# A change to a kernel

A Trainium2 kernel in raw Bass. Each change is traced through the code before it is run; then its result is given, and at the end why.

## The inputs

From the reference program:

~~~python
D_MODEL = 2048
BATCH = 1
SEQ = 1024
DEPTH = 1
HEAD_DIM = 128
N_HEADS = D_MODEL // HEAD_DIM
SB_HEADS = N_HEADS // 2
DSA_HEADS = N_HEADS - SB_HEADS
DSA_KV_HEADS = 2
D_SB = SB_HEADS * HEAD_DIM
D_DSA = DSA_HEADS * HEAD_DIM
D_KV = DSA_KV_HEADS * HEAD_DIM
D_MIX = D_SB + D_DSA
IDX_HEADS = 16
IDX_DIM = 64
TOPK_MAX = 256
ROPE_THETA = 500000.0
ROPE_FRACTION_DIV = 4
Q_BLOCK = 128
EPS = 1e-6
D_IN = 4 * D_SB + 2 * D_DSA + 2 * D_KV + IDX_HEADS * IDX_DIM + IDX_DIM + IDX_HEADS
kernel_name = "hybrid_stickbreak_dsa_block"
_drawn_inputs = setup_inputs
def setup_inputs(seed: int = 0) -> dict:
    key = jax.random.key(seed)
    ks = jax.random.split(key, 8)
    x = jax.random.normal(ks[0], (BATCH, SEQ, D_MODEL), jnp.float32)
    positions = jnp.broadcast_to(jnp.arange(SEQ, dtype=jnp.int32)[None], (BATCH, SEQ))
    norm_g = 1.0 + 0.02 * jax.random.normal(ks[1], (DEPTH, D_MODEL), jnp.float32)
    w_in = jax.random.normal(ks[2], (DEPTH, D_MODEL, D_IN), jnp.float32) * D_MODEL ** -0.5
    sb_out_g = 1.0 + 0.02 * jax.random.normal(ks[3], (DEPTH, D_SB), jnp.float32)
    dsa_out_g = 1.0 + 0.02 * jax.random.normal(ks[4], (DEPTH, D_DSA), jnp.float32)
    w_out = jax.random.normal(ks[5], (DEPTH, D_MIX, D_MODEL), jnp.float32) * D_MIX ** -0.5
    final_g = 1.0 + 0.02 * jax.random.normal(ks[6], (D_MODEL,), jnp.float32)
    return {"x": x, "positions": positions, "norm_g": norm_g, "w_in": w_in,
            "sb_out_g": sb_out_g, "dsa_out_g": dsa_out_g, "w_out": w_out,
            "final_g": final_g}
def setup_inputs(seed=0):
    import zlib
    import numpy as np
    out = dict(_drawn_inputs(seed))
    spreads = {}
    factors = {}
    for name, (base, spread) in spreads.items():
        noise = np.random.default_rng([zlib.crc32(name.encode()), seed]).standard_normal(out[name].shape)
        drawn = base * np.exp(spread * noise) if base else spread * noise
        out[name] = __import__('jax').numpy.asarray(drawn.astype(out[name].dtype))
    for name, factor in factors.items():
        out[name] = (out[name] * factor).astype(out[name].dtype)
    return out
~~~

## The kernel

This version passes the check below. Parts that the changes do not touch are left out, as marked.

~~~python
from contextlib import ExitStack
import numpy as np
import concourse.bass as bass
from concourse import mybir
F32 = mybir.dt.float32
F32R = mybir.dt.float32r
BF16 = mybir.dt.bfloat16
I32 = mybir.dt.int32
ALU = mybir.AluOpType
ACT = mybir.ActivationFunctionType
AX = mybir.AxisListType
ds = bass.ds
P = 128
SEQ = 1024
D_MODEL = 2048
# ... lines 16 to 24 left out
EPS = 1e-6
KT = D_MODEL // P
ST = SEQ // P
HALF = SEQ // 2
# ... lines 29 to 65 left out
def normalise(nc, sem, x, norm_g, ident_d, y_hi, y_lo):
    with ExitStack() as ctx:
        sb = lambda name, shape, dt=F32: ctx.enter_context(nc.sbuf_tensor(name, shape, dt))
        x_sb = [sb(f"x_sb{b}", [P, D_MODEL]) for b in range(2)]
        y_sb = [sb(f"y_sb{b}", [P, D_MODEL]) for b in range(2)]
        g_sb = sb("g_sb", [P, D_MODEL])
        squares = sb("squares", [P, D_MODEL], BF16)
        sumsq = sb("sumsq", [P, 2])
        root = sb("root", [P, 2])
        rstd = sb("rstd", [P, 2])
        eps = sb("eps_n", [P, 1])
        ident = sb("ident_n", [P, P])
        turned = [ctx.enter_context(nc.psum_tensor(f"turned{j}", [P, 4, P], F32)) for j in range(4)]
        x_in = [sem("x_in0"), sem("x_in1")]
        g_in, ident_in, eps_set = sem("g_in"), sem("ident_in"), sem("eps_set")
        summed, rooted, inverted, y_made = sem("summed"), sem("rooted"), sem("inverted"), sem("y_made")
        tile_turned, hi_made, lo_made = sem("tile_turned"), sem("hi_made"), sem("lo_made")
        block = ctx.enter_context(nc.Block())
        @block.sync
        def _(sp):
            sp.dma_start(x_sb[0][:], x[0:P, :]).then_inc(x_in[0], 16)
            sp.dma_start(g_sb[:], norm_g.partition_broadcast(P)).then_inc(g_in, 16)
            sp.dma_start(ident[:], ident_d).then_inc(ident_in, 16)
            sp.dma_start(x_sb[1][:], x[P:2 * P, :]).then_inc(x_in[1], 16)
            with sp.Fori(1, ST // 2) as i:
                for b in range(2):
                    sp.wait_ge(y_made, 2 * i + b - 1)
                    sp.dma_start(x_sb[b][:], x[ds((2 * i + b) * P, P), :]).then_inc(x_in[b], 16)
        @block.gpsimd
        def _(pool):
            nc.gpsimd.memset(eps[:], EPS).then_inc(eps_set, 1)
        @block.scalar
        def _(act):
            act.wait_ge(eps_set, 1)
            def root_of_mean(i, b):
                t = 2 * i + b
                act.wait_ge(x_in[b], 16 * (i + 1))
                nc.scalar.activation(squares[:], x_sb[b][:], ACT.Square,
                                     accum_out=sumsq[:, b:b + 1]).then_inc(summed, 1)
                act.wait_ge(summed, t + 1)
                nc.scalar.activation(root[:, b:b + 1], sumsq[:, b:b + 1], ACT.Sqrt, bias=eps[:],
                                     scale=1.0 / D_MODEL).then_inc(rooted, 1)
# ... lines 108 to 122 left out
        def _(dve):
            dve.wait_ge(g_in, 16)
            def make_y(i, b, first):
                t = 2 * i + b
                dve.wait_ge(rooted, t + 1)
                nc.vector.reciprocal(rstd[:, b:b + 1], root[:, b:b + 1]).then_inc(inverted, 1)
# ... lines 129 to 131 left out
                nc.vector.scalar_tensor_tensor(y_sb[b][:], x_sb[b][:], rstd[:, b:b + 1], g_sb[:],
                                               ALU.mult, ALU.mult).then_inc(y_made, 1)
# ... lines 134 to 149 left out
        def _(pe):
            pe.wait_ge(ident_in, 16)
            def turn(i, b, first):
                t = 2 * i + b
                pe.wait_ge(y_made, t + 1)
                for j in range(4):
                    if not first:
                        pe.wait_ge(lo_made, 4 * t + j - 3)
                    for k in range(4):
                        mm = nc.tensor.transpose(turned[j][:, k, :],
                                                 y_sb[b][:, (4 * j + k) * P:(4 * j + k + 1) * P], ident[:])
                    mm.then_inc(tile_turned, 1)
# ... lines 162 to 166 left out
def project(nc, sem, w_in, positions, inv_freq, sin_sign, trig, window, ident_d, y_hi, y_lo, proj, sel_bias):
    with ExitStack() as ctx:
        sb = lambda name, shape, dt=F32: ctx.enter_context(nc.sbuf_tensor(name, shape, dt))
# ... lines 170 to 195 left out
        w_loaded = [sem(f"w_loaded{g}") for g in range(GRAN)]
        hi_made, lo_made = sem("w_hi_made"), sem("w_lo_made")
        g0_used, half_done, evacuated, stored = sem("g0_used"), sem("half_done"), sem("evacuated"), sem("stored")
        prep_in, prep_set, k_step, k_ready = sem("prep_in"), sem("prep_set"), sem("k_step"), sem("k_ready")
        tile_in, q_step, q_ready = sem("tile_in"), sem("q_step"), sem("q_ready")
        iw_turned, iw_ready = sem("iw_turned"), sem("iw_ready")
        scored, relued, summed = sem("scored"), sem("relued"), sem("head_summed")
        pos_in, trig_step, sines, table_out = sem("pos_in"), sem("trig_step"), sem("sines"), sem("table_out")
        rot_in, rot_step, rot_made, rot_stored = sem("rot_in"), sem("rot_step"), sem("rot_made"), sem("rot_stored")
        topk_step, bias_made, bias_stored = sem("topk_step"), sem("bias_made"), sem("bias_stored")
# ... lines 206 to 213 left out
        def _(sp):
# ... lines 215 to 219 left out
            def store_block(n):
                sp.wait_ge(evacuated, 2 * n + 2)
                sp.dma_start(proj[n], stage[:]).then_inc(stored, 16)
            def load_keys():
                sp.wait_ge(stored, 16 * IDX_BLKS)
# ... lines 225 to 235 left out
                for s in range(4):
                    part = slice(32 * s, 32 * s + 32)
                    cols = slice(QUARTER * s, QUARTER * s + QUARTER)
                    sp.dma_start(rot_table[part], trig.rearrange("f p s -> p f s")[ROWS_DSA, :, cols]).then_inc(prep_in, 16)
            def load_tile(u, first):
                q0 = (u + SEL0) * P
                if not first:
                    sp.wait_ge(scored, IDX_HEADS * u)
                    sp.wait_ge(summed, IDX_HEADS * u)
                queries = proj[B_IQ:B_IQ + IDX_BLKS - 1].rearrange("b p s -> p b s")
                sp.dma_start(q_idx[:], queries[:, :, ds(q0, P)]).then_inc(tile_in, 16)
                for half in (0, IDX_DIM):
                    sp.dma_start(q_swap[half:half + NI], queries[half + NI:half + 2 * NI, :, ds(q0, P)]).then_inc(tile_in, 16)
                    sp.dma_start(q_swap[half + NI:half + 2 * NI], queries[half:half + NI, :, ds(q0, P)]).then_inc(tile_in, 16)
                tables = trig.rearrange("f p s -> p f s")
                sp.dma_start(trig_q[0:32], tables[0:32, :, ds(q0, P)]).then_inc(tile_in, 16)
                sp.dma_start(trig_q[ROWS_DSA], tables[96:128, :, ds(q0, P)]).then_inc(tile_in, 16)
                sp.dma_start(trig_q[64:128], tables[64:128, :, ds(q0, P)]).then_inc(tile_in, 16)
                sp.dma_start(iw_t[0:IDX_HEADS, :], proj[B_IK, IDX_DIM:IDX_DIM + IDX_HEADS, ds(q0, P)]).then_inc(tile_in, 16)
                sp.dma_start(causal[:], window[:, ds(SEQ - P - q0, SEQ)]).then_inc(tile_in, 16)
# ... lines 256 to 263 left out
            def store_rotated(u):
                blocks = proj[ds(B_DQ + ROT_PER_TILE * (u - 1), ROT_PER_TILE)].rearrange("b p s -> p b s")
# ... lines 266 to 274 left out
            with sp.Fori(1, TRIG_BLKS + 1) as n:
# ... lines 276 to 280 left out
            with sp.Fori(TRIG_BLKS + 1, IDX_BLKS) as n:
# ... lines 282 to 286 left out
            with sp.Fori(IDX_BLKS + 1, N_SEL0) as n:
                load_block(n)
                store_block(n - 1)
            def selected(u, first):
# ... lines 291 to 298 left out
                with sp.Fori(1, SEL_BLKS) as j:
# ... lines 300 to 304 left out
            with sp.Fori(1, ST - SEL0) as u:
                selected(u, False)
            store_block(NBLK - 1)
            sp.wait_ge(stored, 16 * NBLK)
            sp.wait_ge(bias_stored, 16 * (ST - SEL0))
# ... lines 310 to 319 left out
        def _(act):
# ... lines 321 to 328 left out
            def evacuate(n, s, first=False):
                act.wait_ge(half_done, 2 * n + s + 1)
                if s == 0 and not first:
                    act.wait_ge(stored, 16 * n)
                nc.scalar.activation(stage[:, s * HALF:(s + 1) * HALF], acc[s][:], ACT.Copy).then_inc(evacuated, 1)
# ... lines 334 to 337 left out
            def relu_tile(u, keys, first):
                for h in range(IDX_HEADS):
                    act.wait_ge(scored, IDX_HEADS * u + h + 1)
                    if not (first and h < 2):
                        act.wait_ge(summed, IDX_HEADS * u + h - 1)
# ... lines 343 to 354 left out
            with act.Fori(TRIG_BLKS + 1, N_SEL0) as n:
                split_and_finish(n)
                evacuate(n, 0)
            def selected(u, keys, first):
# ... lines 359 to 364 left out
                with act.Fori(1, SEL_BLKS) as j:
                    split_and_finish(n + j)
                    evacuate(n + j, 0)
            for u0, count, keys in GROUPS:
# ... lines 369 to 371 left out
                with act.Fori(u0, u0 + count) as u:
# ... lines 373 to 375 left out
        def _(dve):
# ... lines 377 to 380 left out
            def trig_tables():
# ... lines 382 to 386 left out
                def part(which):
                    if which == 0:
                        dve.wait_ge(pos_in, 48)
                        link(nc.vector.tensor_copy(pos[:], pos[:].bitcast(I32)))
                        link(nc.vector.tensor_scalar(angle[:], pos[:], freq[:], None, ALU.mult))
                        link(nc.vector.tensor_scalar(turns[:], angle[:], 1.0 / TWO_PI, ROUNDER, ALU.mult, ALU.add))
                        link(nc.vector.tensor_scalar(turns[:], turns[:], ROUNDER, None, ALU.subtract))
                    elif which == 1:
                        for two_pi_part in TWO_PI_PARTS:
                            link(nc.vector.scalar_tensor_tensor(angle[:], turns[:], -two_pi_part, angle[:],
                                                                ALU.mult, ALU.add))
                        link(nc.vector.tensor_scalar(angle[:], angle[:], PI_BELOW, -PI_BELOW, ALU.min, ALU.max))
                    elif which == 2:
                        dve.wait_ge(sines, 2)
                        link(nc.vector.tensor_tensor(pos[:], half_sin[:], half_sin[:], ALU.mult))
                        link(nc.vector.tensor_scalar(pos[:], pos[:], -2.0, 1.0, ALU.mult, ALU.add))
                        nc.vector.tensor_scalar(turns[:], turns[:], sign[:], None, ALU.mult).then_inc(trig_step, 1)
                return part
            def rotate_keys():
                dve.wait_ge(prep_in, 16 * 15)
                nc.vector.tensor_tensor(work[:], work[:], relus[1][:], ALU.mult).then_inc(k_step, 1)
                for h in range(2):
                    rows = slice(IDX_DIM * h, IDX_DIM * h + IDX_DIM)
                    nc.vector.tensor_tensor(k_idx[h][rows, :], k_idx[h][rows, :], relus[0][rows, :],
                                            ALU.mult).then_inc(k_step, 1)
                dve.wait_ge(k_step, 3)
                for h in range(2):
                    rows = slice(IDX_DIM * h, IDX_DIM * h + IDX_DIM)
                    nc.vector.tensor_tensor(k_idx[h][rows, :], k_idx[h][rows, :], work[rows, :],
                                            ALU.add).then_inc(k_ready, 1)
            def rotate_queries(u):
                dve.wait_ge(tile_in, 16 * TILE_DMAS * (u + 1))
                for f, q in ((0, q_idx), (1, q_swap)):
                    table = trig_q[:, f:f + 1, :].broadcast_to([P, IDX_BLKS - 1, P])
                    nc.vector.tensor_tensor(q[:], q[:], table, ALU.mult).then_inc(q_step, 1)
                dve.wait_ge(q_step, 2 * (u + 1))
                nc.vector.tensor_tensor(q_idx[:], q_idx[:], q_swap[:], ALU.add).then_inc(q_ready, 1)
            def rotate_blocks(u):
                dve.wait_ge(rot_in, 16 * 12 * u)
                for f, q in ((0, rot), (1, rot_swap)):
                    table = rot_table[:, f:f + 1, :].broadcast_to([P, ROT_PER_TILE, QUARTER])
                    nc.vector.tensor_tensor(q[:], q[:], table, ALU.mult).then_inc(rot_step, 1)
                dve.wait_ge(rot_step, 2 * u)
                nc.vector.tensor_tensor(rot[:], rot[:], rot_swap[:], ALU.add).then_inc(rot_made, 1)
            def sum_heads(u, keys):
                dve.wait_ge(iw_turned, u + 1)
                nc.vector.tensor_scalar(iw[:], iw_ps[:, 0:IDX_HEADS], IDX_DIM ** -0.5 * IDX_HEADS ** -0.5,
                                        None, ALU.mult).then_inc(iw_ready, 1)
                dve.wait_ge(iw_ready, u + 1)
                for h in range(IDX_HEADS):
                    dve.wait_ge(relued, IDX_HEADS * u + h + 1)
                    if h:
                        dve.wait_ge(summed, IDX_HEADS * u + h)
                    so_far = work if h else causal
                    nc.vector.scalar_tensor_tensor(work[:, 0:keys], relus[h % 2][:, 0:keys], iw[:, h:h + 1],
                                                   so_far[:, 0:keys], ALU.mult, ALU.add).then_inc(summed, 1)
# ... lines 443 to 456 left out
            with dve.Fori(TRIG_BLKS + 1, IDX_BLKS + 1) as n:
# ... lines 458 to 460 left out
            with dve.Fori(IDX_BLKS + 1, N_SEL0) as n:
                lo_part(n, 0)
                lo_part(n, 1)
            def selected(u, keys, first):
# ... lines 465 to 470 left out
                dve.wait_ge(summed, IDX_HEADS * (u + 1))
                lo_part(n, 1)
                rounds(ROUNDS_PER_BLK, keys)
                with dve.Fori(1, SEL_BLKS) as j:
# ... lines 475 to 480 left out
                nc.vector.tensor_scalar(bias_out[:, 0:keys], work[:, 0:keys], 0.5 * TAKEN, MASKED,
                                        ALU.is_gt, ALU.mult).then_inc(bias_made, 1)
            for u0, count, keys in GROUPS:
# ... lines 484 to 486 left out
                with dve.Fori(u0, u0 + count) as u:
                    selected(u, keys, False)
        @block.tensor
        def _(pe):
            def project_block(n, first=False):
                for s in range(2):
                    cols = slice(s * HALF, (s + 1) * HALF)
                    if not first:
                        pe.wait_ge(evacuated, 2 * n + s - 1)
                    for g in range(GRAN):
                        if s == 0:
                            pe.wait_ge(lo_made, 2 * n + g + 1)
                        for k in range(KG):
# ... lines 500 to 504 left out
                            mm = nc.tensor.matmul(acc[s][:], w_lo[g][:, k, :], y_hi[:, kk, cols],
                                                  start=False, stop=kk == KT - 1)
                        if g == 0 and s == 1:
                            mm.then_inc(g0_used, 1)
                    mm.then_inc(half_done, 1)
            def score_tile(u, keys, first):
# ... lines 511 to 516 left out
                for h in range(IDX_HEADS):
                    if not (first and h < 2):
                        pe.wait_ge(relued, IDX_HEADS * u + h - 1)
                    for c in range(0, keys, HALF):
                        mm = nc.tensor.matmul(rel[h % 2][:, c:c + HALF], q_idx[:, h // 2, :],
                                              k_idx[h % 2][:, c:c + HALF], start=True, stop=True)
                    mm.then_inc(scored, 1)
            project_block(0, True)
            with pe.Fori(1, N_SEL0) as n:
                project_block(n)
            def selected(u, keys, first):
                n = N_SEL0 + SEL_BLKS * u
                score_tile(u, keys, first)
                with pe.Fori(0, SEL_BLKS) as j:
                    project_block(n + j)
            for u0, count, keys in GROUPS:
# ... lines 533 to 535 left out
                with pe.Fori(u0, u0 + count) as u:
# ... lines 537 to 539 left out
UNITS = HEADS_PER_PASS * ST
RING = 8
SCALE = HEAD_DIM ** -0.5
CH = HALF // P
def events_of_pass(pe):
    ev = []
    for u in range(UNITS):
        ev.append((u, 1 if pe else 5, "scores", u))
        ev.append((u + 2, 0, "norm", u))
        ev.append((u + LAG, 2, "turn", u))
    for b in range(HEADS_PER_PASS):
        ev.append((ST * b + LAG - 1, 4, "turn_v", b))
        for c in range(2):
            last = ST * b + CH * c + CH - 1
            ev.append((last + LAG + 1, 3 if pe else 6, "values", (b, c)))
            ev.append((last + LAG + 4 - c, 7, "sumsq", (b, c)))
            ev.append((ST * b + ST - 1 + LAG + 5 + 2 * c, 9, "spread", (b, c)))
        ev.append((ST * b + ST - 1 + LAG + 3, 8, "root", b))
# ... lines 558 to 560 left out
def groups_of(kind, arg):
    if kind == "turn_v":
        return [0, CH]
    return [0, CH] if arg % ST >= CH else [0]
# ... lines 565 to 585 left out
def attend(nc, sem, kind_of_heads, b_q, b_k, b_v, b_g, proj, mixed_t, head_g, ident_d, strict_d, window,
# ... lines 587 to 591 left out
    with ExitStack() as ctx:
        sb = lambda name, shape, dt=F32: ctx.enter_context(nc.sbuf_tensor(f"{k_}_{name}", shape, dt))
        ps = lambda name, shape: ctx.enter_context(nc.psum_tensor(f"{k_}_{name}", shape, F32))
        sm = lambda name: sem(f"{k_}_{name}")
# ... lines 596 to 600 left out
        v = [sb(f"v{b}", [P, ST, P]) for b in both]
        w = [sb(f"w{r}", [P, SEQ]) for r in range(RING)]
        stay = [sb(f"stay{r}", [P, SEQ]) for r in range(RING)] if sb_heads else None
        w_t = [sb(f"w_t{c}", [P, ST, HALF]) for c in range(2)]
        o = [sb(f"o{b}", [P, SEQ]) for b in both]
        var = [sb(f"var{b}", [P, ST]) for b in both]
        rstd = [sb(f"rstd{b}", [P, ST]) for b in both]
        newton = sb("newton", [P, ST])
        silu = [sb(f"silu{b}", [P, SEQ]) for b in both]
        squares = [sb(f"squares{c}", [P, HALF]) for c in range(2)]
        ones = sb("ones", [P, 1])
        ident = sb("ident", [P, P])
        g_sb = sb("g", [P, 8])
# ... lines 614 to 616 left out
        else:
            bias = sb("bias", [P, ST, SEQ], BF16)
# ... lines 619 to 624 left out
        pv = ps("pv", [P, HALF])
        ss = ps("ss", [P, HALF])
# ... lines 627 to 634 left out
        pv_done, pv_read, squared, ss_done, ss_read = sm("pv_done"), sm("pv_read"), sm("squared"), sm("ss_done"), sm("ss_read")
        sigmoided, root_step, rooted, gated = sm("sigmoided"), sm("root_step"), sm("rooted"), sm("gated")
        fin_step, mixed, stored = sm("fin_step"), sm("mixed"), [sm(f"stored{b}") for b in both]
        block = ctx.enter_context(nc.Block())
        QKV_DMAS = 3
        CONST_DMAS = 4 if sb_heads else 2 + ST
        def wait(eng, s, value):
            if not (isinstance(value, int) and value <= 0):
# ... lines 643 to 646 left out
        def tiles_in(kind, arg, j0):
            return CH if kind == "turn_v" else min(CH, arg % ST + 1 - j0)
# ... lines 649 to 654 left out
        def copy_group(eng, op, bank, p, kind, arg):
            for j0 in groups_of(kind, arg):
# ... lines 657 to 663 left out
                else:
                    chunk = arg // CH
                    wait(eng, pv_done, 2 * HEADS_PER_PASS * p + chunk - 1)
                    c0 = arg % CH * P
                    dst = w_t[chunk % 2][:, j0:j0 + n, c0:c0 + P]
                op(dst, tr[bank][:, 0:n, :]).then_inc(copied[bank], 1)
        @block.sync
        def _(sp):
            sp.dma_start(ident[:], ident_d).then_inc(consts_in, 16)
            sp.dma_start(g_sb[:], head_g).then_inc(consts_in, 16)
            if sb_heads:
                sp.dma_start(squares[0][:, 0:P], ident_d).then_inc(consts_in, 16)
                sp.dma_start(squares[1][:, 0:P], strict_d).then_inc(consts_in, 16)
            else:
                for i in range(ST):
                    keys = (i + 1) * P
                    if i < SEL0:
                        sp.dma_start(squares[i][:, 0:keys], window[:, SEQ - keys:SEQ]).then_inc(consts_in, 16)
                    else:
                        sp.dma_start(bias[:, i, 0:keys], sel_bias[i - SEL0, :, 0:keys]).then_inc(consts_in, 16)
            def load_head(p, kv, b, first):
                n = HEADS_PER_PASS * p + b
                if not first:
                    sp.wait_ge(scored, UNITS * (p - 1) + ST * (b + 1))
# ... lines 688 to 690 left out
                if not first:
                    sp.wait_ge(mixed, 2 * n - 2)
                    sp.dma_start(mixed_t[n - 2], o[b][:]).then_inc(stored[b], 16)
# ... lines 694 to 698 left out
            if sb_heads:
                with sp.Fori(1, n_pass) as p:
                    load_pass(p, None)
            else:
                load_pass(1, 0)
                with sp.Fori(2, n_pass) as p:
                    load_pass(p, 1)
            for b in both:
                n = HEADS_PER_PASS * n_pass + b
                sp.wait_ge(mixed, 2 * n - 2)
                sp.dma_start(mixed_t[n - 2], o[b][:]).then_inc(stored[b], 16)
            for b in both:
                sp.wait_ge(stored[b], 16 * n_pass)
        def pool_events(pool, events):
            for kind, p, arg in events:
                if kind == "scores" and sb_heads:
                    r, n = arg % RING, (arg % ST + 1) * P
                    pool.wait_ge(scanned, UNITS * p + arg + 1)
                    nc.gpsimd.tensor_tensor(w[r][:, 0:n - 1], w[r][:, 0:n - 1], stay[r][:, 1:n],
                                            ALU.mult).then_inc(w_ready, 1)
                elif kind == "values":
                    b, c = arg
                    no = chunk_no(p, b, c)
                    part = o[b][:, c * HALF:(c + 1) * HALF]
                    pool.wait_ge(pv_read, no + 1)
                    wait(pool, ss_done, no - 1)
                    nc.gpsimd.tensor_tensor(squares[c][:], part, part, ALU.mult).then_inc(squared, 1)
                elif kind == "root":
                    pool.wait_ge(sigmoided, HEADS_PER_PASS * p + arg + 1)
                    nc.gpsimd.tensor_tensor(silu[arg][:], silu[arg][:], gate[arg][:], ALU.mult).then_inc(gated, 1)
        @block.gpsimd
        def _(pool):
# ... lines 731 to 733 left out
            with pool.Fori(1, n_pass) as p:
# ... lines 735 to 737 left out
        def _(act):
            def copy(dst, src):
                return nc.scalar.activation(dst, src, ACT.Copy)
            def run(events):
                for kind, p, arg in events:
                    if kind == "scores":
                        r, n = arg % RING, (arg % ST + 1) * P
# ... lines 745 to 751 left out
                        else:
                            act.wait_ge(sc_read, unit + 1)
                            nc.scalar.activation(w[r][:, 0:n], w[r][:, 0:n], ACT.Exp, bias=low[:, r:r + 1],
                                                 scale=-1.0, accum_out=den[:, r:r + 1]).then_inc(exped, 1)
                    elif kind in ("turn", "turn_v"):
                        copy_group(act, copy, 0, p, kind, arg)
                    elif kind == "values":
# ... lines 759 to 761 left out
                        if c == 0:
                            wait(act, stored[b], 16 * p)
                        copy(o[b][:, c * HALF:(c + 1) * HALF], pv[:]).then_inc(pv_read, 1)
                    elif kind == "root":
# ... lines 766 to 770 left out
            with act.Fori(1, n_pass) as p:
# ... lines 772 to 774 left out
        def _(dve):
            def run(events):
                for kind, p, arg in events:
                    r = arg % RING if kind in ("scores", "norm") else None
                    if kind == "scores":
                        n = (arg % ST + 1) * P
                        unit = UNITS * p + arg
                        if sb_heads:
                            dve.wait_ge(sc_read, unit + 1)
                            back = stay[r][:, 0:n][:, ::-1]
                            nc.vector.tensor_tensor_scan(back, back, back, 1.0, ALU.mult, ALU.bypass).then_inc(scanned, 1)
                        else:
# ... lines 787 to 789 left out
                            nc.vector.tensor_tensor_reduce(
                                out=w[r][:, 0:n], in0=sc[arg % 2][:, 0:n], in1=bias[:, arg % ST, 0:n], scale=-SCALE,
                                scalar=3.0e38, op0=ALU.add, op1=ALU.min, accum_out=low[:, r:r + 1]).then_inc(sc_read, 1)
                    elif kind == "norm" and not sb_heads:
                        n = (arg % ST + 1) * P
                        unit = UNITS * p + arg
                        dve.wait_ge(exped, unit + 1)
                        nc.vector.reciprocal(inv[:, r:r + 1], den[:, r:r + 1]).then_inc(inverted, 1)
                        dve.wait_ge(inverted, unit + 1)
                        nc.vector.tensor_scalar(w[r][:, 0:n], w[r][:, 0:n], inv[:, r:r + 1], None,
                                                ALU.mult).then_inc(w_ready, 1)
                    elif kind in ("turn", "turn_v"):
                        copy_group(dve, nc.vector.tensor_copy, 1, p, kind, arg)
                    elif kind == "sumsq":
# ... lines 804 to 806 left out
                        nc.vector.tensor_scalar(var[b][:, CH * c:CH * c + CH], ss[:, 0:CH], 1.0 / HEAD_DIM, EPS,
                                                ALU.mult, ALU.add).then_inc(ss_read, 1)
                    elif kind == "root":
                        root(p, arg)
                    elif kind == "spread":
# ... lines 812 to 814 left out
                        part = o[b][:, c * HALF:(c + 1) * HALF]
                        dve.wait_ge(ss_done, use + 1)
                        nc.vector.scalar_tensor_tensor(part, part, g_sb[:, ds(HEADS_PER_PASS * p + b, 1)], ss[:],
                                                       ALU.mult, ALU.mult).then_inc(ss_read, 1)
                        dve.wait_ge(ss_read, use + 1)
                        dve.wait_ge(gated, HEADS_PER_PASS * p + b + 1)
                        nc.vector.tensor_tensor(part, part, silu[b][:, c * HALF:(c + 1) * HALF],
                                                ALU.mult).then_inc(mixed, 1)
            def root(p, b):
                n = HEADS_PER_PASS * p + b
                x, r, t = var[b][:], rstd[b][:], newton[:]
                done = [ROOT_STEPS * n]
                def link(ins):
                    done[0] = done[0] + 1
                    ins.then_inc(root_step, 1)
                    dve.wait_ge(root_step, done[0])
                dve.wait_ge(ss_read, STATS * p + STAT_NO["sumsq", (b, 1)] + 1)
                link(nc.vector.tensor_scalar(t.bitcast(I32), x.bitcast(I32), 1, None, ALU.logical_shift_right))
                link(nc.vector.tensor_scalar(r.bitcast(I32), t.bitcast(I32), -1.0, float(0x5f3759df), ALU.mult, ALU.add))
                for step in range(3):
                    link(nc.vector.scalar_tensor_tensor(t, r, -0.5, r, ALU.mult, ALU.mult))
                    link(nc.vector.tensor_tensor(t, t, x, ALU.mult))
                    last = nc.vector.scalar_tensor_tensor(r, t, 1.5, r, ALU.add, ALU.mult)
                    if step < 2:
                        link(last)
                last.then_inc(rooted, 1)
            dve.wait_ge(consts_in, 16 * CONST_DMAS)
            if sb_heads:
                nc.vector.tensor_copy(ident16[:], squares[0][:, 0:P]).then_inc(converted, 1)
                nc.vector.tensor_copy(strict[:], squares[1][:, 0:P]).then_inc(converted, 1)
            else:
                for i in range(SEL0):
                    keys = (i + 1) * P
                    nc.vector.tensor_copy(bias[:, i, 0:keys], squares[i][:, 0:keys]).then_inc(converted, 1)
                dve.wait_ge(converted, 2)
            run(in_order(0, True))
            with dve.Fori(1, n_pass) as p:
# ... lines 852 to 854 left out
        def _(pe):
            def run(events):
                for kind, p, arg in events:
                    if kind == "scores":
                        b, i = divmod(arg, ST)
# ... lines 860 to 864 left out
                        for c in range(0, keys, HALF):
                            end = min(c + HALF, keys)
                            masked = sb_heads and end == keys
                            mm = nc.tensor.matmul(sc[arg % 2][:, c:end], q[b][:, i * P:(i + 1) * P], k[b][:, c:end],
                                                  start=True, stop=not masked)
                            if masked:
                                mm = nc.tensor.matmul(sc[arg % 2][:, i * P:keys], ident16[:], strict[:],
                                                      start=False, stop=True)
                        mm.then_inc(scored, 1)
                    elif kind in ("turn", "turn_v"):
# ... lines 875 to 880 left out
                        for j0 in groups_of(kind, arg):
                            bank, done = group(p, kind, arg, j0)
                            wait(pe, copied[bank], done - 1)
                            for j in range(j0, j0 + tiles_in(kind, arg, j0)):
                                mm = nc.tensor.transpose(tr[bank][:, j - j0, :], src[:, j * P:(j + 1) * P], ident[:])
                            mm.then_inc(turned[bank], 1)
                    elif kind == "values":
                        b, c = arg
                        last = ST * b + CH * c + CH - 1
                        newest = GROUP_NO["turn", last, groups_of("turn", last)[-1]]
                        for no in (newest, newest - 1):
                            pe.wait_ge(copied[no % 2], half_groups * p + no // 2 + 1)
                        wait(pe, pv_read, chunk_no(p, b, c))
                        tiles = CH * c + CH
                        for j in range(tiles):
                            c0 = max(0, j - CH * c) * P
                            mm = nc.tensor.matmul(pv[:, c0:HALF], v[b][:, j, :], w_t[c][:, j, c0:HALF],
                                                  start=j == 0, stop=j == tiles - 1)
                        mm.then_inc(pv_done, 1)
                    elif kind == "sumsq":
                        b, c = arg
                        pe.wait_ge(squared, chunk_no(p, b, c) + 1)
                        wait(pe, ss_read, STATS * p + STAT_NO[kind, arg])
                        for j in range(CH):
                            mm = nc.tensor.matmul(ss[:, j:j + 1], squares[c][:, j * P:(j + 1) * P], ones[:],
                                                  start=True, stop=True)
                        mm.then_inc(ss_done, 1)
                    elif kind == "spread":
                        b, c = arg
                        pe.wait_ge(rooted, HEADS_PER_PASS * p + b + 1)
                        wait(pe, ss_read, STATS * p + STAT_NO[kind, arg])
                        for j in range(CH):
                            i = CH * c + j
                            mm = nc.tensor.matmul(ss[:, j * P:(j + 1) * P], rstd[b][:, i:i + 1].broadcast_to([P, P]),
                                                  ident[:], start=True, stop=True)
                        mm.then_inc(ss_done, 1)
            pe.wait_ge(set_up, 1)
            pe.wait_ge(consts_in, 16 * CONST_DMAS)
            pe.wait_ge(converted, 2)
            run(in_order(0, True, pe=True))
            with pe.Fori(1, n_pass) as p:
                run(in_order(p, False, pe=True))
            run(left_over(n_pass - 1, pe=True))
def output(nc, sem, mixed_t, w_out, x, final_g, out):
    NC = D_MODEL // HALF
# ... lines 926 to 931 stand in the diff
        m_hi = sb("m_hi", [P, KT, HALF], F32R)
        m_lo = sb("m_lo", [P, KT, HALF], F32R)
# ... lines 934 to 952 stand in the diff
        @block.sync
        def _(sp):
            def load_w(it, c):
                for k in range(KT):
                    sp.wait_ge(w_lo_made, KT * it + k - WR + 1)
                    sp.dma_start(w_raw[k % WR][:], w_out[c, k]).then_inc(w_in[k % WR], 16)
            for k in range(0, KT, RAW):
                load_m_tiles(sp, 0, k)
                for kk in range(k, k + RAW):
                    if kk >= WR:
                        sp.wait_ge(w_lo_made, kk - WR + 1)
                    sp.dma_start(w_raw[kk % WR][:], w_out[0, kk]).then_inc(w_in[kk % WR], 16)
            with sp.Fori(1, NC) as c:
                load_w(c, c)
            load_w(NC, 0)
            with sp.Fori(1, NC) as c:
                load_w(NC + c, c)
# ... lines 970 to 993 stand in the diff
            act.wait_ge(eps_set, 1)
            def m_part(h, k):
# ... lines 996 to 1027 stand in the diff
                dve.wait_ge(m_hi_made, KT * h + k + 1)
                nc.vector.tensor_tensor(m_lo[:, k, :], m_raw[:, k, :], m_hi[:, k, :].bitcast(F32),
                                        ALU.subtract).then_inc(m_lo_made, 1)
            def w_part(it, k):
                r = k % WR
                dve.wait_ge(w_hi_made, KT * it + k + 1)
                nc.vector.tensor_tensor(w_lo[r][:], w_raw[r][:], w_hi[r][:].bitcast(F32),
# ... lines 1035 to 1077 stand in the diff
                for k in range(KT):
                    r = k % WR
                    pe.wait_ge(w_lo_made, KT * it + k + 1)
                    if c0:
                        pe.wait_ge(m_lo_made, KT * h + k + 1)
                    for t in range(HT):
                        rows = slice(t * P, (t + 1) * P)
                        if k == 0 and not first:
                            pe.wait_ge(added, HT * (it - 1) + t + 1)
# ... lines 1087 to 1093 stand in the diff
                    chunk(NC * h + c, h, False)
def hybrid_block(nc, x, positions, norm_g, w_in, head_g, w_out, final_g, inv_freq, sin_sign, ident, strict,
                 window, out):
    proj = nc.dram_tensor("proj", [NBLK, P, SEQ], F32, kind="Internal").ap()
    trig = nc.dram_tensor("trig", [2, P, SEQ], F32, kind="Internal").ap()
    sel_bias = nc.dram_tensor("sel_bias", [ST - SEL0, P, SEQ], BF16, kind="Internal").ap()
    mixed_t = nc.dram_tensor("mixed_t", [KT, P, SEQ], F32, kind="Internal").ap()
    with ExitStack() as ctx:
        sem = lambda name: ctx.enter_context(nc.semaphore(name))
        with ExitStack() as held:
            y_hi = held.enter_context(nc.sbuf_tensor("y_hi", [P, KT, SEQ], F32R))
            y_lo = held.enter_context(nc.sbuf_tensor("y_lo", [P, KT, SEQ], F32R))
            normalise(nc, sem, x, norm_g, ident, y_hi, y_lo)
            project(nc, sem, w_in, positions, inv_freq, sin_sign, trig, window, ident, y_hi, y_lo, proj, sel_bias)
        attend(nc, sem, "sb", B_SBQ, B_SBK, B_SBV, B_SBG, proj, mixed_t[0:SB_HEADS], head_g[0], ident, strict,
               window, sel_bias)
        attend(nc, sem, "dsa", B_DQ, B_DK, B_DV, B_DG, proj, mixed_t[SB_HEADS:KT], head_g[1], ident, strict,
               window, sel_bias)
        output(nc, sem, mixed_t, w_out, x, final_g, out)
def shape_constants():
    inv_freq = np.zeros((P, 1), np.float32)
    sin_sign = np.ones((P, 1), np.float32)
    def rotation(row, half):
        freq = np.power(np.float32(ROPE_THETA), -np.arange(half, dtype=np.float32) / np.float32(half))
        inv_freq[row:row + half, 0] = inv_freq[row + half:row + 2 * half, 0] = freq
        sin_sign[row:row + half, 0] = -1.0
    rotation(0, NI)
    rotation(IDX_DIM, NI)
    rotation(ROWS_DSA.start, NQ)
    rows, cols = np.arange(P)[:, None], np.arange(2 * SEQ - P)[None, :]
    window = np.where(cols <= rows + SEQ - P, 0.0, MASKED).astype(np.float32)
    strict = np.where(np.arange(P)[None, :] < rows, 0.0, MASKED)
    return {
        "inv_freq": inv_freq, "sin_sign": sin_sign, "ident": np.eye(P, dtype=np.float32),
        "strict": strict.astype(np.float32), "window": window,
    }
def kernel(x, positions, norm_g, w_in, sb_out_g, dsa_out_g, w_out, final_g):
    import concourse.bacc as bacc
    from concourse.bass_utils import run_bass_kernel_spmd
    w = np.zeros((D_MODEL, NBLK * P), np.float32)
    w[:, :D_IN] = np.asarray(w_in)[0]
    w = w.reshape(GRAN, KG, P, NBLK, P).transpose(3, 0, 2, 1, 4)[ORDER]
    wo = np.asarray(w_out)[0].reshape(KT, P, D_MODEL // HALF, HALF).transpose(2, 0, 1, 3)
    head_g = np.stack([np.asarray(g)[0].reshape(8, P).T for g in (sb_out_g, dsa_out_g)])
# ... lines 1138 to 1145 left out
    out = nc.dram_tensor("out", (SEQ, D_MODEL), F32, kind="ExternalOutput").ap()
    hybrid_block(nc, out=out, **args)
    r = run_bass_kernel_spmd(nc, [arrays], core_ids=[0])
    return r.results[0]["out"].reshape(1, SEQ, D_MODEL)
~~~

## The check

Each version is built for the chip and then run in the instruction-level simulator with its race detector on. The run must end, and the outputs must be finite and agree with the reference within bounds. A version can fail by a data race, a semaphore race, a deadlock, NaN or inf, wrong values, a read of memory that it has not written, or a refusal by the build. The simulator fills memory that was never written with NaN and refuses most reads of bytes that still belong to an earlier tile. The race detector takes semaphore waits and drains, with what follows from them, as order. Queue order serves between TensorE's matmuls and transposes, except in the row-tile case below; on another engine it does not order a compute instruction's write after an earlier compute instruction's read, whatever the distance. It also counts as data races, when nothing orders them, two engines on one PSUM bank and 32-partition quadrant, reads included; two matmuls from different row tiles of one tiling mode into one bank and quadrant; and two Pool instructions in which different Q7 cores both read or both write the same 16 partitions, the cores being counted from each operand's start partition. A wait on an engine's compute instruction covers its earlier compute instructions. Most reads of SBUF or PSUM bytes last written under another tensor's name are refused, padding included.

## Change 1, to the kernel above

~~~diff
--- before.py
+++ after.py
@@ -926,6 +926,7 @@
     HT = ST // 2
     WR = 4
     RAW = 4
+    FIRST_ADD = WR - 1
     with ExitStack() as ctx:
         sb = lambda name, shape, dt=F32: ctx.enter_context(nc.sbuf_tensor(name, shape, dt))
         m_raw = sb("m_raw", [P, KT, HALF])
@@ -934,19 +935,26 @@
         w_raw = [sb(f"wo_raw{r}", [P, HALF]) for r in range(WR)]
         w_hi = [sb(f"wo_hi{r}", [P, HALF], F32R) for r in range(WR)]
         w_lo = [sb(f"wo_lo{r}", [P, HALF], F32R) for r in range(WR)]
-        x2 = sb("x2", [P, HT, D_MODEL])
+        x2 = sb("x2", [P, ST, D_MODEL])
         g_sb = sb("final_g_sb", [P, D_MODEL])
-        squares = sb("squares_o", [P, D_MODEL], BF16)
+        squares = sb("squares_o", [P, HT, HALF], BF16)
         eps = sb("eps_o", [P, 1])
-        stat = [sb(f"stat{t}", [P, 8]) for t in range(HT)]
+        parts = sb("parts", [P, ST, NC])
+        total = sb("total", [P, ST])
+        stat = [sb(f"stat{t}", [P, 8]) for t in range(ST)]
         acc = [ctx.enter_context(nc.psum_tensor(f"oacc{t}", [P, HALF], F32)) for t in range(HT)]
         m_in = [[sem(f"m_in{h}_{k}") for k in range(KT // RAW)] for h in range(2)]
         x_in, g_in, eps_set = sem("x_in"), sem("fg_in"), sem("eps_o_set")
         w_in = [sem(f"wo_in{r}") for r in range(WR)]
         m_hi_made, m_lo_made, w_hi_made, w_lo_made = sem("m_hi_made"), sem("m_lo_made"), sem("wo_hi_made"), sem("wo_lo_made")
-        k_done, added = sem("k_done"), sem("added")
-        summed, rooted, scaled, fin_step, stored = sem("o_summed"), sem("o_rooted"), sem("o_scaled"), sem("o_fin_step"), sem("o_stored")
+        k_done, added, squared = sem("k_done"), sem("added"), sem("o_squared")
+        totalled, rooted, scaled, fin_step, stored = sem("totalled"), sem("o_rooted"), sem("o_scaled"), sem("o_fin_step"), sem("o_stored")
         block = ctx.enter_context(nc.Block())
+        STEPS = KT - 1 + HT
+        def k_used(it, k):
+            if k < 0:
+                return k_used(it - 1, KT + k)
+            return STEPS * it + (STEPS if k == KT - 1 else k + 1)
         def load_m_tiles(eng, h, k):
             eng.dma_start(m_raw[:, k:k + RAW, :],
                           mixed_t[k:k + RAW, :, h * HALF:(h + 1) * HALF].rearrange("k p s -> p k s")).then_inc(m_in[h][k // RAW], 16)
@@ -970,24 +978,19 @@
         @block.gpsimd
         def _(pool):
             nc.gpsimd.memset(eps[:], EPS).then_inc(eps_set, 1)
-            def load_x(h):
-                if h:
-                    pool.wait_ge(stored, 16 * HT)
-                for t in range(HT):
-                    pool.dma_start(x2[:, t, :], x[(HT * h + t) * P:(HT * h + t + 1) * P, :]).then_inc(x_in, 16)
-            def store(h):
-                for t in range(HT):
-                    pool.wait_ge(scaled, HT * h + t + 1)
-                    pool.dma_start(out[(HT * h + t) * P:(HT * h + t + 1) * P, :], x2[:, t, :]).then_inc(stored, 16)
             pool.wait_ge(w_lo_made, KT // 2)
-            load_x(0)
+            for t in range(HT):
+                pool.dma_start(x2[:, t, :], x[t * P:(t + 1) * P, :]).then_inc(x_in, 16)
             pool.dma_start(g_sb[:], final_g.partition_broadcast(P)).then_inc(g_in, 16)
             pool.wait_ge(m_lo_made, KT)
             for k in range(0, KT, RAW):
                 load_m_tiles(pool, 1, k)
-            store(0)
-            load_x(1)
-            store(1)
+            pool.wait_ge(x_in, 16 * HT)
+            for t in range(HT, ST):
+                pool.dma_start(x2[:, t, :], x[t * P:(t + 1) * P, :]).then_inc(x_in, 16)
+            for t in range(ST):
+                pool.wait_ge(scaled, t + 1)
+                pool.dma_start(out[t * P:(t + 1) * P, :], x2[:, t, :]).then_inc(stored, 16)
             pool.wait_ge(stored, 16 * ST)
         @block.scalar
         def _(act):
@@ -996,32 +999,54 @@
                 if k % RAW == 0:
                     act.wait_ge(m_in[h][k // RAW], 16)
                 if h:
-                    act.wait_ge(k_done, KT * (NC - 1) + k + 1)
+                    act.wait_ge(k_done, k_used(NC - 1, k))
                 nc.scalar.activation(m_hi[:, k, :], m_raw[:, k, :], ACT.Copy).then_inc(m_hi_made, 1)
             def w_part(it, k, first=False):
                 r = k % WR
                 act.wait_ge(w_in[r], 16 * ((KT // WR) * it + k // WR + 1))
                 if not (first and k < WR):
-                    act.wait_ge(k_done, KT * it + k - WR + 1)
+                    act.wait_ge(k_done, k_used(it, k - WR))
                 nc.scalar.activation(w_hi[r][:], w_raw[r][:], ACT.Copy).then_inc(w_hi_made, 1)
-            def norms(h):
+            def square(it, h, c):
                 for t in range(HT):
-                    act.wait_ge(added, HT * (NC - 1 + NC * h) + t + 1)
-                    nc.scalar.activation(squares[:], x2[:, t, :], ACT.Square,
-                                         accum_out=stat[t][:, 0:1]).then_inc(summed, 1)
-                    act.wait_ge(summed, HT * h + t + 1)
-                    nc.scalar.activation(stat[t][:, 1:2], stat[t][:, 0:1], ACT.Sqrt, bias=eps[:],
+                    act.wait_ge(added, HT * it + t + 1)
+                    if not (isinstance(it, int) and it == 0):
+                        act.wait_ge(squared, HT * (it - 1) + t + 1)
+                    nc.scalar.activation(squares[:, t, :], x2[:, HT * h + t, ds(c * HALF, HALF)], ACT.Square,
+                                         accum_out=parts[:, HT * h + t, ds(c, 1)]).then_inc(squared, 1)
+            def root(h):
+                for t in range(HT * h, HT * h + HT):
+                    act.wait_ge(totalled, t + 1)
+                    nc.scalar.activation(stat[t][:, 1:2], total[:, t:t + 1], ACT.Sqrt, bias=eps[:],
                                          scale=1.0 / D_MODEL).then_inc(rooted, 1)
-            for h in range(2):
+            def chunk(it, h, c):
                 for k in range(KT):
-                    m_part(h, k)
-                    w_part(NC * h, k, h == 0)
-                if h:
-                    norms(0)
-                with act.Fori(1, NC) as c:
-                    for k in range(KT):
-                        w_part(NC * h + c, k)
-            norms(1)
+                    w_part(it, k)
+                    if k == WR - 1:
+                        square(it - 1, h, c)
+            for k in range(KT):
+                m_part(0, k)
+                w_part(0, k, True)
+            chunk(1, 0, 0)
+            with act.Fori(2, NC - 1) as it:
+                chunk(it, 0, it - 1)
+            for k in range(KT):
+                w_part(NC - 1, k)
+                if k == WR - 1:
+                    square(NC - 2, 0, NC - 2)
+                if k:
+                    m_part(1, k - 1)
+            m_part(1, KT - 1)
+            for k in range(KT):
+                w_part(NC, k)
+                if k == WR - 1:
+                    square(NC - 1, 0, NC - 1)
+                if k == WR:
+                    root(0)
+            with act.Fori(1, NC) as c:
+                chunk(NC + c, 1, c - 1)
+            square(2 * NC - 1, 1, NC - 1)
+            root(1)
         @block.vector
         def _(dve):
             def m_part(h, k):
@@ -1035,43 +1060,62 @@
                                         ALU.subtract).then_inc(w_lo_made, 1)
             def add(it, h, c):
                 dve.wait_ge(x_in, 16 * HT * (h + 1))
-                dve.wait_ge(k_done, KT * (it + 1))
                 for t in range(HT):
-                    part = x2[:, t, ds(c * HALF, HALF)]
+                    dve.wait_ge(k_done, STEPS * it + KT + t)
+                    part = x2[:, HT * h + t, ds(c * HALF, HALF)]
                     nc.vector.tensor_tensor(part, acc[t][:], part, ALU.add).then_inc(added, 1)
-            def norms(h):
-                dve.wait_ge(g_in, 16)
-                for t in range(HT):
-                    s = stat[t]
-                    n = 5 * (HT * h + t)
-                    dve.wait_ge(rooted, HT * h + t + 1)
-                    nc.vector.reciprocal(s[:, 2:3], s[:, 1:2]).then_inc(fin_step, 1)
-                    nc.vector.tensor_scalar(s[:, 3:4], s[:, 0:1], 1.0 / D_MODEL, EPS, ALU.mult, ALU.add).then_inc(fin_step, 1)
-                    dve.wait_ge(fin_step, n + 2)
-                    nc.vector.tensor_scalar(s[:, 4:5], s[:, 2:3], s[:, 2:3], s[:, 3:4], ALU.mult, ALU.mult).then_inc(fin_step, 1)
-                    dve.wait_ge(fin_step, n + 3)
-                    nc.vector.tensor_scalar(s[:, 5:6], s[:, 4:5], -0.5, 1.5, ALU.mult, ALU.add).then_inc(fin_step, 1)
-                    dve.wait_ge(fin_step, n + 4)
-                    nc.vector.tensor_tensor(s[:, 6:7], s[:, 5:6], s[:, 2:3], ALU.mult).then_inc(fin_step, 1)
-                    dve.wait_ge(fin_step, n + 5)
-                    nc.vector.scalar_tensor_tensor(x2[:, t, :], x2[:, t, :], s[:, 6:7], g_sb[:],
-                                                   ALU.mult, ALU.mult).then_inc(scaled, 1)
-            for h in range(2):
+            def norm(t):
+                s = stat[t]
+                n = 5 * t
+                if t == 0:
+                    dve.wait_ge(g_in, 16)
+                dve.wait_ge(rooted, t + 1)
+                nc.vector.reciprocal(s[:, 2:3], s[:, 1:2]).then_inc(fin_step, 1)
+                nc.vector.tensor_scalar(s[:, 3:4], total[:, t:t + 1], 1.0 / D_MODEL, EPS, ALU.mult, ALU.add).then_inc(fin_step, 1)
+                dve.wait_ge(fin_step, n + 2)
+                nc.vector.tensor_scalar(s[:, 4:5], s[:, 2:3], s[:, 2:3], s[:, 3:4], ALU.mult, ALU.mult).then_inc(fin_step, 1)
+                dve.wait_ge(fin_step, n + 3)
+                nc.vector.tensor_scalar(s[:, 5:6], s[:, 4:5], -0.5, 1.5, ALU.mult, ALU.add).then_inc(fin_step, 1)
+                dve.wait_ge(fin_step, n + 4)
+                nc.vector.tensor_tensor(s[:, 6:7], s[:, 5:6], s[:, 2:3], ALU.mult).then_inc(fin_step, 1)
+                dve.wait_ge(fin_step, n + 5)
+                nc.vector.scalar_tensor_tensor(x2[:, t, :], x2[:, t, :], s[:, 6:7], g_sb[:],
+                                               ALU.mult, ALU.mult).then_inc(scaled, 1)
+            def sum_parts(h):
+                for t in range(HT * h, HT * h + HT):
+                    dve.wait_ge(squared, HT * NC * h + HT * (NC - 1) + t - HT * h + 1)
+                    nc.vector.tensor_reduce(total[:, t:t + 1], parts[:, t, :], AX.X, ALU.add).then_inc(totalled, 1)
+            def chunk(it, h, c):
                 for k in range(KT):
-                    m_part(h, k)
-                    w_part(NC * h, k)
-                    if h and k == WR - 1:
-                        add(NC - 1, 0, NC - 1)
-                if h:
-                    norms(0)
-                with dve.Fori(1, NC) as c:
-                    for k in range(WR):
-                        w_part(NC * h + c, k)
-                    add(NC * h + c - 1, h, c - 1)
-                    for k in range(WR, KT):
-                        w_part(NC * h + c, k)
+                    if k == FIRST_ADD:
+                        add(it - 1, h, c)
+                    w_part(it, k)
+            for k in range(KT):
+                m_part(0, k)
+                w_part(0, k)
+            with dve.Fori(1, NC - 1) as it:
+                chunk(it, 0, it - 1)
+            for k in range(KT):
+                if k == FIRST_ADD:
+                    add(NC - 2, 0, NC - 2)
+                w_part(NC - 1, k)
+                if k:
+                    m_part(1, k - 1)
+            m_part(1, KT - 1)
+            for k in range(KT):
+                if k == FIRST_ADD:
+                    add(NC - 1, 0, NC - 1)
+                w_part(NC, k)
+                if k == WR:
+                    sum_parts(0)
+                if k > WR and k % 2 and (k - WR) // 2 < HT:
+                    norm((k - WR) // 2)
+            with dve.Fori(1, NC) as c:
+                chunk(NC + c, 1, c - 1)
             add(2 * NC - 1, 1, NC - 1)
-            norms(1)
+            sum_parts(1)
+            for t in range(HT, ST):
+                norm(t)
         @block.tensor
         def _(pe):
             def chunk(it, h, c0, first=False):
@@ -1087,7 +1131,8 @@
                         nc.tensor.matmul(acc[t][:], m_hi[:, k, rows], w_hi[r][:], start=k == 0, stop=False)
                         nc.tensor.matmul(acc[t][:], m_hi[:, k, rows], w_lo[r][:], start=False, stop=False)
                         mm = nc.tensor.matmul(acc[t][:], m_lo[:, k, rows], w_hi[r][:], start=False, stop=k == KT - 1)
-                    mm.then_inc(k_done, 1)
+                        if k == KT - 1 or t == HT - 1:
+                            mm.then_inc(k_done, 1)
             for h in range(2):
                 chunk(NC * h, h, True, h == 0)
                 with pe.Fori(1, NC) as c:
~~~

### Trace

1. The diff in its order, with NC=4, KT=16, HT=4, ST=8, WR=4.
- Constants: adds `FIRST_ADD = WR - 1` = 3.
- SBUF: `x2` goes from 4 to 8 row tiles; `squares` becomes [P,4,512] BF16; `parts` [P,8,4] and `total` [P,8] are new; there are 8 `stat` tiles.
- Semaphores: `squared` and `totalled` come in and `summed` goes. STEPS = 15+4 = 19, with helper `k_used`.
- Pool: loads x rows 0-3, g, the second m half, x rows 4-7, then does eight stores.
- ACT: k_done waits renumbered; per-chunk `square`; `root`; m_part(1,·) interleaved into chunk 3.
- DVE: `add` waits per t; adds `sum_parts` and `norm`; interleaves m_part(1,·) into chunk 3.
- PE: `k_done` is incremented at t==3 for each k, and at every t for k==15.

2. k_done numbering. PE increments once for each of k=0..14 and four times at k=15, 19 in all. After chunks 0, 1, 2 it reads 19, 38, 57. `k_used(it,k)` gives 19·it+k+1 for k<15 and 19·(it+1) for k=15, and k_used(1,-4) = k_used(0,12) = 13. `add` waits for 19·it+16+t; for it=0, t=0 that is 16, which is the increment on the (k=15, t=0) matmul. MATMULs complete in program order, as the Trainium skill states under TensorE, and the increments are attached to the matmuls. The numbering agrees.

3. Does the earlier `add` put DVE and PE on one bank? Each `acc[t]` is 512 fp32, one bank. When DVE reads acc[0] of chunk 0, PE may write acc[1]..acc[3], which are other banks. PE returns to acc[0] only after `pe.wait_ge(added, HT * (it - 1) + t + 1)`. The bank × quadrant collision rule of the Trainium skill's PSUM page is kept.

4. Space. In KiB per partition: m_raw, m_hi and m_lo 96; twelve w tiles of 2 give 24; x2 64; g 8; squares 4. That makes 196, plus 4+128+32+256 bytes. About 208 KiB is usable, so it fits. Semaphores grow by one net; their total cannot be formed from the printed lines.

5. ACT chunk 1. w_part(1,0..3) waits for k_done 13, 14, 15, 19. Then square(0,0,0) waits for added 1..4, writes `squares[:, t, :]`, and skips the squared wait because `it` is the integer 0. Chunk 2's square(1) waits for added 5..8 and squared 1..4, which covers the write-after-write on `squares`. The columns of `parts` are distinct: c=0, then c=1.

6. DVE chunk 1: w_part(1,0..2), then add(0,0,0), then w_part(1,3..15). Could this stall? The first three parts need w_hi_made 17..19. ACT supplies these once chunk 0 on PE reaches k_done 15, and PE finishes chunk 0 without any add. Then add(0) brings added to 4, PE starts chunk 1, and ACT's square proceeds. `w_lo[r]` is overwritten only after `dve.wait_ge(w_hi_made, ...)`, behind ACT's k_done wait, so PE's reads come first. Chunk 2 is the same with added rising to 8. `dve.Fori(1, NC - 1)` covers it=1 and 2 only, hence add(0) and add(1). On entry to chunk 3, added is 8.

7. Chunk 3 on DVE, unrolled:
- k=0: w_part(3,0).
- k=1: w_part(3,1), then `m_part(1, k - 1)` = m_part(1,0).
- k=2: w_part(3,2), m_part(1,1).
- k=3: add(2,0,2), w_part(3,3), m_part(1,2).

m_part(1,0) begins with `dve.wait_ge(m_hi_made, KT * h + k + 1)` = 17. The first half produced 16 increments.

8. Who supplies the 17th? ACT in its own chunk 3: w_part(3,0), w_part(3,1), then m_part(1,0), which has `act.wait_ge(k_done, k_used(NC - 1, k))` = k_used(3,0) = 19·3+1 = 58. k_done is 57 after chunk 2, so 58 is the increment of chunk 3's k=0, t=3 matmul.

9. Can PE reach that matmul? In chunk 3 at k=0, t=0, `not first` holds and PE waits for added ≥ 4·2+0+1 = 9. Added is 8 until DVE runs add(2,0,2). That is issued at k=3, after m_part(1,0) at k=1. Could another engine raise `added`? Its only increment is the tensor_tensor inside `add` on DVE. Could m_hi_made reach 17 otherwise? Only ACT's m_part increments it among the printed lines, and its wait for 58 stands first.

The circle is therefore: DVE waits for m_hi_made 17, ACT waits for k_done 58, PE waits for added 9, and the add is queued behind DVE's wait. No schedule escapes it, since each engine issues its waits in program order.

10. Does a shifted count save it? k=0 contributes one increment, at t=3, so 58 could not come from t=0 alone. Even t=0 needs added 9. The order in chunk 3 is fixed by `if k == FIRST_ADD:` with 3 and `if k:` from 1. The ordinary chunks carry no m_part ahead of their add, so they do not hit this.

11. Pool at that point: the m half is loaded after m_lo_made 16, and x rows 4-7 after x_in 64, so wait 64 counts only the first four loads. Its first store waits for scaled 1, which never comes; this follows from the circle. Sync's loads of w(3,·) depend on w_lo_made, which also stops.

12. The later parts: sum_parts(0) waits for squared 13..16, the last squares of half 0; norm(t) uses fin_step 5t, consistent over t=0..7; second-half adds wait for x_in 128. Nothing there is reached.

13. Weighing. The traced accesses of chunks 0 to 2 are ordered by added, k_done, w_hi_made and squared, and no unwritten read appeared. The first failure to be expected is the three-engine circle at the start of chunk 3 of the output stage, and it is certain on every schedule. The forecast is a deadlock.

Verdict before the run: it deadlocks (chance of passing: 2 in 100).

### Result

The version deadlocked.

~~~text
DeadlockException: Deadlock detected!
simulate(): machine quiescent with 15 timeline(s) still parked — deadlock:
  Core 0: DVE waits for ACT, ACT waits for PE, PE waits for DVE.
  The program has branches, so an instruction said to be still to come may never run.
  Core 0: DVE is stuck at I-7304 (TensorTensor, kernel.py:1054): m_hi_made (Sem218) is 16 and must be >= 17. ACT I-6740 (Activation, kernel.py:1003) would add 1, but ACT is stuck at it; 15 more instructions would add to it.
  Core 0: ACT is stuck at I-6740 (Activation, kernel.py:1003): k_done (Sem222) is 57 and must be >= 58. PE I-7914 (Matmult, kernel.py:1133) adds 1 on each pass of its loop, and PE is stuck in that loop at I-7894; 56 more instruc
~~~

## Trying a fix

Steps 7 to 9 found this circle: DVE at m_hi_made 17, ACT at k_done 58, PE inside its loop, for want of added 9. Change 1's m_part(1, k - 1) in chunk 3, which from k=1 stands ahead of the add at `FIRST_ADD = WR - 1`, sets it off; with the m_parts left there the add must precede m_part(1,0), hence k at most 1. The message is cut.

~~~diff
--- before.py
+++ after.py
@@ -927,5 +927,5 @@
     WR = 4
     RAW = 4
-    FIRST_ADD = WR - 1
+    FIRST_ADD = 1
     with ExitStack() as ctx:
         sb = lambda name, shape, dt=F32: ctx.enter_context(nc.sbuf_tensor(name, shape, dt))
~~~

In chunk 3 add(2,0,2) now runs after w_part(3,0) and before m_part(1,0). It needs only k_done 54 to 57, brings added to 12, and lets PE reach 58. All four uses of FIRST_ADD move earlier, but their k_done waits depend on finished chunks only; counts and space stay. The main risk is a fault hidden in the unreached second half: its counts for squared, totalled, rooted and x_in recount consistently, so passing is likely. Chance of passing: 91 in 100.

The patched version passed the check.

The pass confirms the earlier add and the second half; no chip ran it. The patch cures the fault but gives up lead: each later chunk has one w_part, not three, before its add. Changing only chunk 3's test was untried. "All four uses" is loose: `if k == FIRST_ADD:` stands three times, one serving two loops. "Needs only" omits `dve.wait_ge(x_in, 16 * HT * (h + 1))`, 64, met since add(0,0,0).

## Why change 1 failed

The deciding rule is that each engine issues its waits in program order; the order of the waits is read from the code. Before the change, the second half's m_parts ran in the next chunk. Of PE they waited only for chunk 3's matmuls, for which add(2,0,2), earlier in DVE's order, had already freed the accumulators.

A chip would hang too, since the Trainium skill's hang page lists unsatisfiable semaphore waits as a cause. Not run.

The trace in hindsight. The forecast was right, and steps 7 to 9 decided it. The recount agrees on STEPS 19, k_used(3,0) = 58, `added` 8 on entry to chunk 3, and `squared` 13..16 for `sum_parts(0)`. The patched version keeps the new buffers, the per-t adds, the renumbered waits and the second half's code, so its pass settles the doubts on them under the check, the semaphore total of step 4 included. The deadlock needed no left-out line; step 9 named its one reliance on the printed lines, and the runs bear it out.

To carry over. When work that waits on a consumer's progress is moved into an earlier pipelined chunk, check on each in-order engine whether it now stands ahead of the instruction that frees that consumer's buffer, and compute the semaphore values at entry to that chunk.
